# A change to a kernel

A Trainium2 kernel in raw Bass. Each change is traced through the code before it is run; then its result is given, and at the end why.

## The inputs

From the reference program:

~~~python
D_MODEL = 1024
BATCH = 1
SEQ = 256
DEPTH = 2
GRID_W = 64
CTX_LEN = 256
BLOCK = 128
ROPE_BASE = 10000.0
EPS = 1e-6
NEG_INF = -1e30
DA_HEADS = 4
DA_DIM = 32
DA_VDIM = 2 * DA_DIM
HY_WIDTH = 256
HY_SHORT = 3
HY_BANDS = 16
HY_EMB = 1 + 2 * HY_BANDS
HY_FF = 64
HY_SHIFT = 0.05
HY_FAST_DECAY = 0.3
HY_SLOW_DECAY = 1.5
HY_TARGET = 1e-2
WA_HEADS = 4
WA_KV_HEADS = 2
WA_GROUP = WA_HEADS // WA_KV_HEADS
WA_DIM = 64
WINDOW = 128
CF_WIDTH = 256
CF_TAPS = 31
N_BRANCH = 4
BRANCH_W = 256
N_GROUPS = 4
EXP_PER_GROUP = 4
N_EXPERTS = N_GROUPS * EXP_PER_GROUP
TOP_K = 2
D_EXPERT = 512
MOE_BLOCK = 256
OFF_A = 0
W_A = 4 * DA_HEADS * DA_DIM + DA_HEADS * DA_VDIM
OFF_B = OFF_A + W_A
W_B = 3 * HY_WIDTH
OFF_C = OFF_B + W_B
W_C = (WA_HEADS + 2 * WA_KV_HEADS) * WA_DIM
OFF_D = OFF_C + W_C
W_D = 2 * CF_WIDTH
OFF_G = OFF_D + W_D
D_IN = OFF_G + N_BRANCH * D_MODEL
kernel_name = 'hybrid_diffusion_trunk'
~~~

The reference program's inputs, by name, type and shape:

~~~text
x: float32 [1, 256, 1024]
c: float32 [1, 1024]
ctx: float32 [1, 256, 1024]
c_ctx: float32 [1024]
w_mod: float32 [2, 1024, 6144]
b_mod: float32 [2, 6144]
norm1_g: float32 [2, 1024]
norm2_g: float32 [2, 1024]
w_in: float32 [2, 1024, 6656]
b_gate: float32 [2, 4096]
da_qn: float32 [2, 32]
da_kn: float32 [2, 32]
da_lam: float32 [2, 4, 32]
da_subln: float32 [2, 64]
hy_conv_w: float32 [2, 3, 768]
hy_conv_b: float32 [2, 768]
hf_w1: float32 [2, 33, 64]
hf_b1: float32 [2, 64]
hf_w2: float32 [2, 64, 64]
hf_b2: float32 [2, 64]
hf_w3: float32 [2, 64, 64]
hf_b3: float32 [2, 64]
hf_w4: float32 [2, 64, 512]
hf_freq: float32 [2, 64]
hy_bias: float32 [2, 256]
wa_qn: float32 [2, 64]
wa_kn: float32 [2, 64]
wa_sink: float32 [2, 4]
cf_dw_w: float32 [2, 31, 256]
cf_dw_b: float32 [2, 256]
cf_ln_g: float32 [2, 256]
cf_ln_b: float32 [2, 256]
w_branch: float32 [2, 4, 256, 1024]
w_out: float32 [2, 1024, 1024]
w_rg: float32 [2, 1024, 4]
b_rg: float32 [2, 4]
w_re: float32 [2, 1024, 16]
b_re: float32 [2, 16]
w1: float32 [2, 16, 1024, 512]
w3: float32 [2, 16, 1024, 512]
w2: float32 [2, 16, 512, 1024]
~~~

## The kernel

This version passes the check below. Parts that the changes do not touch are left out, as marked.

~~~python
import math
from contextlib import ExitStack
import concourse.bass as bass
from concourse import mybir
import numpy as np
ALU = mybir.AluOpType
ACT = mybir.ActivationFunctionType
AX = mybir.AxisListType
F32 = mybir.dt.float32
I32 = mybir.dt.int32
U32 = mybir.dt.uint32
P = 128
D = 1024
KD = D // P
DEPTH = 2
SEQ = 256
TILES = 4
EPS = 1e-6
NEG = -1e30
NE = 16
PAIRS = NE // 2
HALF = P // 2
FE = 512
BRANCHES = (3, 1, 0, 2)
TAPS = 31
PAD = TAPS // 2
BANKS = 8
RING = 3
WCH = 4096
C_N1, C_N2, C_BMOD, C_BGATE = 0, 8, 16, 64
C_HYW, C_HYB, C_HYBIAS = 96, 114, 120
C_CFW, C_CFB, C_LNG, C_LNB = 122, 184, 186, 188
C_HF = 190
NC = 194
R_QN, R_KN, R_WQ, R_WK, R_SUB, R_BR, R_SINK, R_LAM = 0, 32, 64, 128, 192, 256, 276, 280
NR = 408
HF_COLS = 64 * 3 + 512
TWO_PI = 2.0 * math.pi
PI_HI = 6.28125
PI_LO = TWO_PI - PI_HI
MAGIC = 1.5 * 2.0 ** 23
SIN_MAX = 3.1415925
def constants():
    f = np.float64
    L, N = SEQ, 2 * SEQ
# ... lines 46 to 52 left out
    dft = np.concatenate([np.cos(ang), sin_nyq], 1)
# ... lines 54 to 60 left out
    idft = np.concatenate([inv_c, inv_s], 0)
# ... lines 62 to 65 left out
    feat = np.concatenate([tl, np.cos(wb), np.sin(wb)], 1)
    featT = np.zeros((P, L))
    featT[:33] = feat.T
    deltas = np.abs(np.linspace(math.log(1e-2) / 0.3, math.log(1e-2) / 1.5, 256, dtype=np.float32))
    win = np.exp(-tl.astype(f) * deltas[None].astype(f)) + 0.05
    win2 = np.concatenate([win, win], 1)
    win2[0, 256:] = 0
    def tiles(a):
        return a.reshape(-1, P, a.shape[1]).transpose(1, 0, 2).reshape(P, -1)
    def rope(d):
        qd = d // 4
        inv = 10000.0 ** (-np.arange(qd, dtype=f) / qd)
        row, col = np.arange(SEQ) // 64, np.arange(SEQ) % 64
        c, s = [], []
        for pos in (row, col):
            a = pos[:, None] * inv[None]
            c += [np.cos(a), np.cos(a)]
            s += [-np.sin(a), np.sin(a)]
        return tiles(np.concatenate(c, 1)), tiles(np.concatenate(s, 1))
    i = np.arange(P)
    mask = np.zeros((P, 2, P))
# ... lines 87 to 90 left out
    rank = np.tile(np.arange(4, 0, -1.0), (P, 1))
    before = (i[:, None] < i[None]) / 256.0
    expert = np.tile(np.arange(NE, dtype=f), (P, 1))
    token = i[:, None] + P * np.arange(TILES)[None]
    e = np.arange(NE)
    paired = np.tile((e % 2) * HALF * (NE // 2) + e // 2, (P, 1))
    parts = dict(ident=np.eye(P), mean=np.full((P, P), 1 / 256), dft=tiles(dft), idft=tiles(idft),
                 win=tiles(win2), mask=mask.reshape(P, -1), feat=featT,
                 cosa=ca, sina=sa, cosc=cc, sinc=sc, rank=rank, before=before, expert=expert, token=token, paired=paired)
    at, off = {}, 0
    for n, a in parts.items():
        at[n] = (off, a.shape[1])
        off += a.shape[1]
    return np.concatenate(list(parts.values()), 1).astype(np.float32), at
CONST_AT = constants()[1]
NCONST = sum(n for _, n in CONST_AT.values())
def live(l):
    return TILES if l < DEPTH - 1 else 2
def paired(l):
    return live(l) == 2
def blocks(l):
    return PAIRS if paired(l) else NE
def room(l):
    return HALF if paired(l) else P
def more_blocks(l):
    return -(-(live(l) * P - room(l)) // P)
MORE_AT = P * PAIRS + P * PAIRS // 2
def more_list_at(l):
    return MORE_AT if paired(l) else NE * P
def more_y_at(l):
    return MORE_AT if paired(l) else NE * P
HEADS_OF = {"A": (0, 1, 2, 3), "C": (0, 2, 1, 3)}
def unit_of(b, t, h):
    return t * 4 + HEADS_OF[b].index(h)
def spread(main, side):
    out, n = [], 0
    for i, g in enumerate(main):
        upto = (i + 1) * len(side) // len(main)
        out += [g] + side[n:upto]
        n = upto
    return out
def merge(main, side):
    return [s for g in spread(main, side) for s in g]
def mod_steps(l, chunks):
    out = []
    for c in chunks:
        out += [("T", ("mod", l, c)), ("S", ("modrow", l, c))]
        out += [("T", ("modT", l, c)), ("V", ("modcol", l, c))]
    return out
def gate_steps(l, chunks):
    return [s for c in chunks for v in range(live(l) // 2)
            for s in (("T", ("modB", l, c, v)), ("V", ("modgate", l, c, v)))]
def filter_groups(l):
    net = [[("T", ("hf", l, n)), ("V", ("hfarg", l, n)), ("S", ("hfsin", l, n))] for n in (1, 2, 3)]
    net += [[("T", ("hf4", l, i)), ("V", ("hfwin", l, i)), ("S", ("hfsq", l, i))] for i in range(2)]
    spectrum = [[("T", ("fnorm", l)), ("V", ("fnorms", l))]]
    spectrum += [[("T", ("fdft", l, m)), ("S", ("fdftout", l, m))] for m in range(4)]
    return net, spectrum
def norm_steps(l, n, tiles):
    out = [("S", ("sq", l, n, t)) for t in tiles]
    out += [("V", ("rstd", l, n, tiles[0], tiles[-1] + 1))]
    out += [("S" if t % 2 else "V", ("xn", l, n, t)) for t in tiles]
    return out
def normed_with(l, n, t):
    last = live(l) - 1
    return (0, TILES) if n == 1 else (last, last + 1) if t == last else (0, last)
def modulated_steps(l, n):
    out = [("V", ("modfin", l, n))]
    for k in range(KD):
        out += [("T", ("hT", l, n, k)), ("V" if k % 2 else "S", ("hTout", l, n, k))]
    return out
def layer_order(l):
    tt = live(l)
    mods = [mod_steps(l, [c]) for c in range(4, 12)]
    pads = [("V", ("pads", l)), ("S", ("lamexp", l)), ("V", ("lam", l))]
    if l == 0:
        net, spectrum = filter_groups(l)
        first = [mod_steps(l, [c]) for c in range(4)]
        o = pads + first[0] + first[1] + norm_steps(l, 1, range(TILES)) + first[2] + first[3] + modulated_steps(l, 1)
    else:
        net, spectrum = [], []
        norms = norm_steps(l, 1, range(TILES))
        o = norms[:TILES] + mods[4] + mods[5] + norms[TILES:] + mods[6] + mods[7] + modulated_steps(l, 1) + pads
        mods = [[] for _ in mods]
    zd = {j: [("T", ("zD", l, j)), ("S" if j >= 2 else "V", ("zDout", l, j))] for j in range(4)}
    zb = [[("T", ("zB", l, j)), ("S", ("zBout", l, j))] for j in range(6)]
    zc_ = [[("T", ("zC", l, t)), ("S", ("zCout", l, t))] for t in range(TILES)]
    hyconv = [[("V", ("hyconv", l, j))] for j in range(6)]
    cfconv = {(j, h): [("V", ("cfconv", l, j, h))] for j in range(2) for h in range(2)}
    dft = [[("T", ("dft", l, f)), ("S", ("dftout", l, f))] for f in range(4)]
    o += merge([zd[2], zd[0], zd[3], zd[1]], net)
    o += merge([zb[0], cfconv[0, 0], zb[1], hyconv[0], hyconv[1]], spectrum)
    row_of, col_of = [g[:2] for g in mods], [g[2:] for g in mods]
    o += row_of[0] + zb[2] + col_of[0] + cfconv[0, 1] + zb[3] + row_of[1] + hyconv[2] + hyconv[3] + zb[4] + col_of[1]
    o += row_of[2] + zb[5] + col_of[2] + cfconv[1, 0] + row_of[3] + zc_[0] + col_of[3] + hyconv[4] + hyconv[5]
    o += [("V", ("vx", l))] + row_of[4] + zc_[1] + col_of[4]
    for i in range(2):
        o += [("T", ("vxT", l, i)), ("S", ("vxTout", l, i))]
    o += cfconv[1, 1] + row_of[5] + zc_[2] + col_of[5] + dft[0] + dft[1] + row_of[6] + dft[2] + dft[3] + col_of[6]
    o += row_of[7] + zc_[3] + col_of[7]
    o += [("T", ("lnmean", l)), ("V", ("xc", l)), ("S", ("xcsq", l)), ("V", ("spec", l)), ("T", ("lnvar", l))]
    o += [("V", ("lnv", l)), ("S", ("lntanh", l))]
    for j in range(2):
        o += [("T", ("idft", l, j)), ("V", ("hyout", l, j))]
    o += [("V", ("lnout", l))]
    def gate_groups(bi, first):
        out = []
        for j in range(KD):
            out += [[("T", ("gate", l, bi, j)), ("S", ("gtanh", l, bi, j))],
                    [("T", ("br", l, bi, j)), ("V", ("gmul", l, bi, j))]
                    + ([] if first else [("P", ("gadd", l, bi, j))])]
        return out
    conformer = gate_groups(3, True)
    o += merge(conformer[:KD], [])
    for t in range(TILES):
        if t < tt:
            o += [("T", ("zAq", l, t)), ("S", ("zAqout", l, t))]
        o += [("T", ("zAk", l, t)), ("S", ("zAkout", l, t)), ("P", ("sqA", l, t)), ("V", ("ssA", l, t))]
    o += [("V", ("rsA", l))]
    projections = [[("P", ("sqC", l, t)), ("V", ("ssC", l, t))] for t in range(TILES)]
    def prepared(b):
        groups = [[("V", ("rope" + b, l, t))] for t in range(TILES)]
        turns = [[("T", ("qkT" + b, l, t)), ("S", ("qkTout" + b, l, t))] for t in range(TILES)]
        return groups[:2] + [g for t in range(TILES - 2) for g in (groups[t + 2], turns[t])] + turns[-2:]
    def attention(b):
        units = [(t, h) for t in range(tt) for h in HEADS_OF[b]]
        groups, turn = [], []
        for i in range(len(units) + 1):
            if i < len(units) and i % 2 == 0:
                groups += [[("T", ("s" + b, l, t, h, n)) for t, h in units[i:i + 2] for n in range(2 if b == "A" else 1)]]
            if i:
                groups[-1] += [("V", ("p" + b, l, *units[i - 1]))]
            if i < len(units):
                groups[-1] += [("V", ("mx" + b, l, *units[i])), ("S", ("ex" + b, l, *units[i]))]
            if i:
                t, h = units[i - 1]
                groups += turn
                turn = []
                groups += [[("T", ("pT" + b, l, t, h)), ("S", ("pTout" + b, l, t, h))]]
                if h == 3 and b == "C":
                    groups += [[("T", ("yC", l, t)), ("S", ("yToutC", l, t))]]
                elif h == 3:
                    groups += [[("T", ("y" + b, l, t)), ("V", ("yn" + b, l, t))]]
                    turn = [[("T", ("yT" + b, l, t)), ("S", ("yTout" + b, l, t))]]
        return groups + turn
    ahead = []
    for c in range(1 if l + 1 < DEPTH else 0):
        steps = mod_steps(l + 1, [c])
        ahead += [steps[:2], steps[2:]]
    o += merge(conformer[KD:] + projections + spread(gate_groups(1, False), ahead),
               prepared("A") + attention("A") + [[("V", ("rsC", l))]] + prepared("C"))
    o += merge(gate_groups(0, False), attention("C"))
    net, spectrum = filter_groups(l + 1) if l + 1 < DEPTH else ([], [])
    o += merge(gate_groups(2, False), net)
    o += gate_steps(l, (4, 5))
    for t in range(tt):
        for hf in range(2):
# ... lines 248 to 253 left out
    o += [("T", ("lg", l)), ("S", ("lgrow", l)), ("T", ("lgT", l)), ("V", ("lgout", l))]
    o += [("V", ("route1", l)), ("S", ("rexp1", l)), ("V", ("route2", l)), ("S", ("rexp2", l)), ("V", ("route3", l))]
    for t in range(tt):
        for hf in range(2):
            o += [("T", ("hb", l, t, hf)), ("S", ("hbout", l, t, hf))]
        o += [("S", ("hstore", l, t))]
    ahead = [mod_steps(l + 1, [c]) if l + 1 < DEPTH else [] for c in range(1, 8)]
    o += ahead[0] + ahead[1] + [("T", ("rank", l)), ("V", ("slots", l)), ("P", ("list", l))]
    o += gate_steps(l, (10, 11)) + ahead[2]
    for g in spectrum:
        o += g
    o += [("T", ("experts", l)), ("S", ("experts", l)), ("V", ("experts", l)), ("P", ("experts", l))]
    o += ahead[3] + ahead[4]
    for t in range(tt):
        o += [("S", ("weigh", l, t)), ("V", ("xup2", l, t))]
        if t == 1:
            o += ahead[5] + ahead[6]
    return o
def chunks_of(name):
    kind, l, rest = name[0], name[1], name[2:]
    if kind == "mod":
        return [("wmod", l, rest[0])]
    if kind in ("zD", "zAq", "zAk", "zC"):
        return [("win", l, {"zD": 0, "zAq": 3, "zAk": 4, "zC": 5}[kind])]
    if kind == "zB":
        return [("win", l, 1 + rest[0] // 4)]
    if kind == "gate":
        return [("win", l, 6 + 2 * rest[0] + rest[1] // 4)]
    if kind == "br":
        return [("wbr", l, rest[0])]
    if kind == "wo":
        return [("wout", l, rest[1])]
    if kind == "experts":
        return [("w1", l), ("w3", l), ("w2", l)]
    return []
ORDER = [("S", ("silu", 0))] + [s for l in range(DEPTH) for s in layer_order(l)]
STEPS = {e: [n for x, n in ORDER if x == e] for e in "TVSP"}
COUNT = {e: {n: i + 1 for i, n in enumerate(STEPS[e])} for e in "TVSP"}
# ... lines 292 to 294 left out
    first = {}
# ... lines 296 to 298 left out
    held, places, before = [None] * RING, [], []
# ... lines 300 to 307 left out
CHUNKS, PLACE, BEFORE = plan_ring()
CHUNK_AT = {name: i for i, (name, _) in enumerate(CHUNKS)}
def loads_before(i):
    return sum(blocks(CHUNKS[j][0][1]) if CHUNKS[j][0][0] in ("w1", "w3", "w2") else 1
               for j in range(i) if PLACE[j] == PLACE[i])
# ... lines 313 to 334 left out
def bank_of(name):
    return (COUNT["T"][name] - 1) % BANKS
def check_order():
    at = {s: i for i, s in enumerate(ORDER)}
    for i in range(BANKS, len(STEPS["T"])):
        for s in readers(STEPS["T"][i - BANKS]):
            assert at[s] < at[("T", STEPS["T"][i])], (STEPS["T"][i], s)
check_order()
def build_trunk(nc, xin, ccol, const, cols, rows, hfw, wr, wmod, win, wbr, wout, w1, w3, w2, out):
    with ExitStack() as ctx:
        def sb(name, shape, dt=F32):
            return ctx.enter_context(nc.sbuf_tensor(name, shape, dt))
        def sem(name):
            return ctx.enter_context(nc.semaphore(name))
        x = sb("x", [P, TILES, D])
        hT = sb("hT", [P, KD, 512])
        con = sb("con", [P, NCONST])
        col = sb("col", [P, DEPTH, NC])
        row = sb("row", [P, NR * DEPTH])
        hw = sb("hw", [64, HF_COLS])
# ... lines 355 to 358 left out
        yT = sb("yT", [P, 2, 2, 512])
# ... lines 360 to 385 left out
        def part(t, at, *shape):
            size = int(np.prod(shape))
            ap = t[:, at:at + size]
            if len(shape) == 2:
                return ap.rearrange("p (a b) -> p a b", a=shape[0])
            if len(shape) == 3:
                return ap.rearrange("p (a b c) -> p a b c", a=shape[0], b=shape[1])
            return ap
        zb = part(m, 0, 2, 2, 258)
# ... lines 395 to 453 left out
        ps = ctx.enter_context(nc.psum_tensor("ps", [P, BANKS, 512], F32))
        h2_dram = nc.dram_tensor("h2_scratch", (TILES * P, D), F32, kind="Internal").ap()
        y_dram = nc.dram_tensor("y_scratch", (TILES * NE * P, D), F32, kind="Internal").ap()
        list_dram = nc.dram_tensor("list_scratch", (TILES * P * NE, 1), U32, kind="Internal").ap()
        def c(name, cols_=None):
            at, n = CONST_AT[name]
            return con[:, at:at + n]
        ident = c("ident")
# ... lines 462 to 465 left out
        def rowp(l, at, n):
            return row[:, l * NR + at:l * NR + at + n]
        def streams(l):
            return live(l) // 2
        def bank(name):
            return ps[:, bank_of(name), :]
        tensor_done, vector_done, scalar_done, pool_done = (
            sem("tensor_done"), sem("vector_done"), sem("scalar_done"), sem("pool_done"))
        vector_chain = sem("vector_chain")
        params_landed = sem("params_landed")
        cond_landed = sem("cond_landed")
        ident_landed = sem("ident_landed")
        router_landed = sem("router_landed")
        x_landed = sem("x_landed")
        hfw_landed = sem("hfw_landed")
        const_landed = sem("const_landed")
        chunk_landed = [sem(f"chunk_landed{i}") for i in range(RING)]
        out_stored = sem("out_stored")
        list_cleared = sem("list_cleared")
# ... lines 485 to 517 left out
        done_of = {"T": tensor_done, "V": vector_done, "S": scalar_done, "P": pool_done}
        def tensor(*name):
            return COUNT["T"][name]
        def vector(*name):
            return COUNT["V"][name]
        def scalar(*name):
            return COUNT["S"][name]
        def pool(*name):
            return COUNT["P"][name]
        def chunk(name):
            return ring[:, PLACE[CHUNK_AT[name]], :]
        def chunk3(name, n=KD):
            return chunk(name).rearrange("p (k n) -> p k n", k=n)
        odd_at = {"w1": n_[:, 0:WCH], "w3": hT[:, :, :].rearrange("p k n -> p (k n)"), "w2": wide[:, :]}
        def odd3(w, n=KD):
            return odd_at[w].rearrange("p (k n) -> p k n", k=n)
        def landed(name):
            return 16 * (loads_before(CHUNK_AT[name]) + 1)
        def assignments(eng, l):
            eng.wait_ge(vector_done, vector("slots", l))
            return eng.value_load(flag[0:1, 0:1], min_val=0, max_val=TILES * P)
        block = ctx.enter_context(nc.Block())
        @block.sync
        def _(sp):
            source = {"wmod": wmod, "win": win, "wbr": wbr, "wout": wout}
            experts_weights = {"w1": w1, "w3": w3, "w2": w2}
            sp.dma_start(cc[:], ccol).then_inc(cond_landed, 16)
            sp.dma_start(col[:], cols).then_inc(params_landed, 16)
            sp.dma_start(ident, const[:, 0:P]).then_inc(ident_landed, 16)
            for i, (name, _) in enumerate(CHUNKS):
                if BEFORE[i] is not None:
                    old, last = CHUNKS[BEFORE[i]]
                    if old[0] == "w1":
                        sp.wait_ge(gate_done, (old[1] + 1) * NE)
                    elif old[0] == "w3":
# ... lines 553 to 635 left out
                    continue
                src = source[name[0]][name[1], name[2]]
                width = src.shape[1]
                if name[0] == "win" and name[2] in (2, 3):
                    width = WCH // 2
                sp.dma_start(place[:, 0:width], src[:, 0:width]).then_inc(here, 16)
                if i == 1:
                    sp.dma_start(row[:], rows).then_inc(params_landed, 16)
                    sp.dma_start(x[:], xin).then_inc(x_landed, 16)
                if name == ("win", 0, 0):
                    sp.dma_start(con[:, P:NCONST], const[:, P:NCONST]).then_inc(const_landed, 16)
                    sp.dma_start(hw[:], hfw[0]).then_inc(hfw_landed, 16)
                    sp.dma_start(wrt[:], wr).then_inc(router_landed, 16)
                if name == ("wbr", 0, 2):
                    sp.wait_ge(tensor_done, tensor("hf4", 0, 1))
                    sp.dma_start(hw[:], hfw[1]).then_inc(hfw_landed, 16)
            for t in range(2):
                sp.wait_ge(vector_done, vector("xup2", DEPTH - 1, t))
# ... lines 654 to 656 left out
        def _(pe):
            seen = set()
            def use(name):
                if name not in seen:
                    seen.add(name)
                    i = CHUNK_AT[name]
                    pe.wait_ge(chunk_landed[PLACE[i]], landed(name))
            pe.wait_ge(ident_landed, 16)
            for n, name in enumerate(STEPS["T"]):
                kind, l, rest = name[0], name[1], name[2:]
                W = 128 * live(l)
# ... lines 668 to 671 left out
                if kind == "mod":
                    (ch,) = rest
                    use(("wmod", l, ch))
                    if n == 0:
                        pe.wait_ge(vector_done, COUNT["V"][("pads", 0)])
                    w = chunk3(("wmod", l, ch))
                    for k in range(KD):
# ... lines 679 to 694 left out
                elif kind == "hT":
                    nn, k = rest
                    T = TILES if nn == 1 else live(l)
# ... lines 698 to 730 left out
                        last = pe.matmul(b[:, 0:wid], hT[:, k, t * P:(t + 1) * P], w[:, k, 0:wid],
                                         start=(k == 0), stop=(k == KD - 1))
                    last.then_inc(tensor_done, 1)
                elif kind == "hf":
                    (i,) = rest
                    pe.wait_ge(hfw_landed, 16 * (l + 1))
                    pe.wait_ge(const_landed, 16)
                    if i == 1:
                        last = pe.matmul(b[0:64, 0:256], hw[0:33, 0:64], c("feat")[0:33, :], start=True, stop=True)
                    else:
                        pe.wait_ge(scalar_done, scalar("hfsin", l, i - 1))
                        last = pe.matmul(b[0:64, 0:256], hw[0:64, 64 * (i - 1):64 * i], hfa[0:64, (i - 1) % 2, :],
                                         start=True, stop=True)
                    last.then_inc(tensor_done, 1)
                elif kind == "hf4":
                    pe.wait_ge(scalar_done, scalar("hfsin", l, 3))
                    last = pe.matmul(b, hfa[0:64, 1, rest[0] * P:(rest[0] + 1) * P], hw[0:64, 192:704],
                                     start=True, stop=True)
                    last.then_inc(tensor_done, 1)
                elif kind == "fnorm":
                    pe.wait_ge(scalar_done, scalar("hfsq", l, 1))
                    for cch in range(2):
                        for i in range(2):
                            for side in range(2):
                                at = side * 256 + cch * P
                                last = pe.matmul(b[:, cch:cch + 1], hf2[:, i, at:at + P], c("mean")[:, 0:1],
                                                 start=(i + side == 0), stop=(i + side == 2))
# ... lines 758 to 770 left out
                elif kind in ("lnmean", "lnvar"):
                    if kind == "lnmean":
                        pe.wait_ge(vector_done, vector("cfconv", l, 1, 1))
                        src = cv
                    else:
                        pe.wait_ge(scalar_done, scalar("xcsq", l))
                        src = sqd
                    for j in range(2):
# ... lines 779 to 791 left out
                    for i in range(2):
                        last = pe.matmul(b[:, 0:W], dft_c[:, i, f * P:(f + 1) * P], ut[:, i, 0:W],
                                         start=(i == 0), stop=(i == 1))
                    last.then_inc(tensor_done, 1)
                elif kind == "idft":
                    (cch,) = rest
                    pe.wait_ge(vector_done, vector("spec", l))
                    for s in range(streams(l)):
                        for f in range(4):
                            at = s * 256 + cch * P
                            last = pe.matmul(b[:, s * 256:(s + 1) * 256], us[:, f, at:at + P], idft_c[:, f, :],
                                             start=(f == 0), stop=(f == 3))
                    last.then_inc(tensor_done, 1)
                elif kind == "br":
                    bi, j = rest
                    use(("wbr", l, bi))
                    if bi == 3:
                        pe.wait_ge(vector_done, vector("lnout", l))
                    elif bi == 1:
                        pe.wait_ge(vector_done, vector("hyout", l, 1))
# ... lines 812 to 907 left out
                elif kind == "rank":
                    pe.wait_ge(vector_done, vector("route3", l))
                    T = live(l)
# ... lines 911 to 918 left out
                elif kind == "experts" and paired(l):
# ... lines 920 to 927 left out
                    def turn_tokens():
                        for k in range(KD):
                            last = pe.transpose(ps[:, k // 4, (k % 4) * P:(k % 4 + 1) * P], xg[:, k * P:(k + 1) * P], ident)
                        last.then_inc(tokens_turned, 1)
                    def both_halves(bnk, left, even, odd, cols_, n_k):
                        for k in range(n_k):
                            pe.matmul(ps[0:HALF, bnk, :], left[:, k, 0:HALF], even[:, k, cols_],
                                      start=(k == 0), stop=(k == n_k - 1), skip_group_check=True)
                            last = pe.matmul(ps[HALF:P, bnk, :], left[:, k, HALF:P], odd[:, k, cols_],
                                             start=(k == 0), stop=(k == n_k - 1), skip_group_check=True)
                        return last
                    def gate_and_up(e):
                        pe.wait_ge(turned_low, base + e + 1)
                        pe.wait_ge(turned_high, base + e + 1)
                        pe.wait_ge(u_ready, base + e)
                        pe.wait_ge(place["w1"], first["w1"] + e * 16)
                        pe.wait_ge(odd_landed["w1"], e * 16 + 16)
                        both_halves(2, xgT, wg, wg2, slice(0, FE), KD).then_inc(gate_done, 1)
                        pe.wait_ge(place["w3"], first["w3"] + e * 16)
                        pe.wait_ge(odd_landed["w3"], e * 16 + 16)
                        both_halves(3, xgT, wu, wu2, slice(0, FE), KD).then_inc(up_done, 1)
                    def turn_u(e):
                        pe.wait_ge(u_ready, base + e + 1)
                        for f in range(4):
                            last = pe.transpose(ps[:, 4, f * P:(f + 1) * P], u[:, f * P:(f + 1) * P], ident)
                        last.then_inc(u_turned, 1)
                    def down(e):
                        pe.wait_ge(uT_ready, base + e + 1)
                        pe.wait_ge(place["w2"], first["w2"] + e * 16)
                        pe.wait_ge(odd_landed["w2"], e * 16 + 16)
                        pe.wait_ge(y_low, base + e)
                        both_halves(5, uT, wd, wd2, slice(0, FE), 4).then_inc(down_low, 1)
                        pe.wait_ge(y_high, base + e)
                        both_halves(6, uT, wd, wd2, slice(FE, D), 4).then_inc(down_high, 1)
# ... lines 962 to 999 left out
                elif kind == "experts":
# ... lines 1001 to 1007 left out
                    def turn_tokens():
                        for k in range(KD):
                            last = pe.transpose(ps[:, k // 4, (k % 4) * P:(k % 4 + 1) * P], xg[:, k * P:(k + 1) * P], ident)
                        last.then_inc(tokens_turned, 1)
                    def gate_and_up(e):
                        pe.wait_ge(turned_low, base + e + 1)
                        pe.wait_ge(turned_high, base + e + 1)
                        if l or not isinstance(e, int):
                            pe.wait_ge(u_ready, base + e)
                        pe.wait_ge(place["w1"], first["w1"] + e * 16)
                        for k in range(KD):
                            last = pe.matmul(ps[:, 2, :], xgT[:, k, :], wg[:, k, :], start=(k == 0), stop=(k == KD - 1))
                        last.then_inc(gate_done, 1)
                        pe.wait_ge(place["w3"], first["w3"] + e * 16)
                        for k in range(KD):
                            last = pe.matmul(ps[:, 3, :], xgT[:, k, :], wu[:, k, :], start=(k == 0), stop=(k == KD - 1))
                        last.then_inc(up_done, 1)
                    def turn_u(e):
                        pe.wait_ge(u_ready, base + e + 1)
                        for f in range(4):
                            last = pe.transpose(ps[:, 4, f * P:(f + 1) * P], u[:, f * P:(f + 1) * P], ident)
                        last.then_inc(u_turned, 1)
# ... lines 1030 to 1093 left out
        def _(act):
            act.wait_ge(cond_landed, 16)
            for n, name in enumerate(STEPS["S"]):
                kind, l, rest = name[0], name[1], name[2:]
                W = 128 * live(l)
# ... lines 1099 to 1195 left out
                    act.wait_ge(tensor_done, tensor("dft", l, f))
# ... lines 1197 to 1285 left out
                    def turned(e):
                        act.wait_ge(tokens_turned, base + e + 1)
                        act.wait_ge(up_done, base + e)
                        act.activation(xgT[:, 4:8, :], ps[:, 1, :].rearrange("p (k n) -> p k n", n=P), ACT.Copy)\
                           .then_inc(turned_high, 1)
                    def tanh(e):
                        act.wait_ge(gate_done, base + e + 1)
                        act.wait_ge(u_ready, base + e)
                        act.activation(eth, ps[:, 2, :], ACT.Tanh, scale=0.5).then_inc(tanh_ready, 1)
                    def result(e):
                        act.wait_ge(down_high, base + e + 1)
                        act.wait_ge(y_stored, (base + e) * 16)
                        act.activation(ysb[:, 512:D], ps[:, 6, :], ACT.Copy).then_inc(y_high, 1)
                        act.wait_ge(y_high, base + e + 1)
                        act.wait_ge(y_low, base + e + 1)
                        rows_of = y_dram[0:PAIRS * P, :].rearrange("(e p) d -> e p d", p=P)
                        act.dma_start(rows_of[e], ysb).then_inc(y_stored, 16)
                    def turned_u(e):
                        act.wait_ge(u_turned, base + e + 1)
                        act.activation(uT, ps[:, 4, :].rearrange("p (f n) -> p f n", n=P), ACT.Copy).then_inc(uT_ready, 1)
# ... lines 1306 to 1323 left out
                    def turned(e):
                        act.wait_ge(tokens_turned, base + e + 1)
                        act.activation(xgT[:, 4:8, :], ps[:, 1, :].rearrange("p (k n) -> p k n", n=P), ACT.Copy)\
                           .then_inc(turned_high, 1)
                    def tanh(e):
                        act.wait_ge(gate_done, base + e + 1)
                        if l or not isinstance(e, int):
                            act.wait_ge(u_ready, base + e)
                        act.activation(eth, ps[:, 2, :], ACT.Tanh, scale=0.5).then_inc(tanh_ready, 1)
                    def result(e):
                        act.wait_ge(down_high, base + e + 1)
                        if l or not isinstance(e, int) or e:
                            act.wait_ge(y_stored, (base + e) * 16)
                        act.activation(ysb[:, 512:D], ps[:, 6, :], ACT.Copy).then_inc(y_high, 1)
                        act.wait_ge(y_high, base + e + 1)
                        act.wait_ge(y_low, base + e + 1)
                        rows_of = y_dram[0:NE * P, :].rearrange("(e p) d -> e p d", p=P)
                        act.dma_start(rows_of[e], ysb).then_inc(y_stored, 16)
                    def turned_u(e):
                        act.wait_ge(u_turned, base + e + 1)
                        act.activation(uT, ps[:, 4, :].rearrange("p (f n) -> p f n", n=P), ACT.Copy).then_inc(uT_ready, 1)
# ... lines 1345 to 1371 left out
        def _(gp):
# ... lines 1373 to 1375 left out
            for n, name in enumerate(STEPS["P"]):
                kind, l, rest = name[0], name[1], name[2:]
                W = 128 * live(l)
# ... lines 1379 to 1434 left out
                    def gather_y(rows_):
                        gp.wait_ge(scalar_done, scalar("experts", l))
                        gp.wait_ge(tensor_done, tensor("experts", l))
                        for t in range(tt):
                            for q, dst in enumerate((xn, y2)):
                                at = (2 + q) * TILES + t
                                gp.indirect_dma_start(out=dst[:, t, :], out_offset=None, in_=y_dram[0:rows_, :],
                                                      in_offset=bass.IndirectOffsetOnAxis(ap=idx[:, at:at + 1], axis=0))\
                                  .then_inc(y_gathered[t], 16)
# ... lines 1444 to 1467 left out
        def _(v):
            links = [0]
            def link(ins):
                links[0] += 1
                ins.then_inc(vector_chain, 1)
                v.wait_ge(vector_chain, links[0])
            def rsqrt(y, a, t, last=False):
                link(v.tensor_scalar(y.bitcast(I32), a.bitcast(I32), 1, None, ALU.logical_shift_right))
                link(v.tensor_scalar(y.bitcast(I32), y.bitcast(I32), -1.0, float(0x5f3759df), ALU.mult, ALU.add))
                for i in range(3):
                    link(v.scalar_tensor_tensor(out=t, in0=y, scalar=-0.5, in1=y, op0=ALU.mult, op1=ALU.mult))
                    link(v.tensor_tensor(t, t, a, ALU.mult))
                    ins = v.scalar_tensor_tensor(out=y, in0=t, scalar=1.5, in1=y, op0=ALU.add, op1=ALU.mult)
                    if last and i == 2:
                        return ins
                    link(ins)
            def rope(zt, rs, l, t, parts, d, cosn, sinn):
                for k, (lo, hi, g0, gain) in enumerate(parts):
                    G = (hi - lo) // d
                    X = zt[:, t, lo:hi].rearrange("p (g d) -> p g d", d=d)
# ... lines 1488 to 1499 left out
                    R = rt[:, 0, 0:hi - lo].rearrange("p (g d) -> p g d", d=d)
# ... lines 1501 to 1511 left out
            def first_max(one_hot, a, top, r, tt):
                A3 = lambda s: s.rearrange("p (t g) -> p t g", g=4)
                link(v.tensor_tensor(A3(r), A3(a), top.unsqueeze(2).broadcast_to([P, tt, 4]), ALU.is_equal))
                link(v.tensor_tensor(A3(r), A3(r), c("rank").unsqueeze(1).broadcast_to([P, tt, 4]), ALU.mult))
                link(v.tensor_reduce(top, A3(r), AX.X, ALU.max))
                link(v.tensor_tensor(A3(one_hot), A3(r), top.unsqueeze(2).broadcast_to([P, tt, 4]), ALU.is_equal))
            gm = [s for s in STEPS["V"] if s[0] == "gmul"]
            v.wait_ge(cond_landed, 16)
            for n, name in enumerate(STEPS["V"]):
                kind, l, rest = name[0], name[1], name[2:]
                tt = live(l)
                W = 128 * tt
                if n:
                    v.wait_ge(vector_done, n)
                if kind == "pads":
# ... lines 1527 to 1535 left out
                    link(v.memset(n_[:, 0:1144], 0.0))
                    v.wait_ge(params_landed, 16 * 2)
                    link(v.tensor_scalar(hbg[:], col[:, l, C_BGATE:C_BGATE + 32], 0.5, None, ALU.mult))
                    lam = rowp(l, R_LAM, 128).rearrange("p (a b n) -> p a b n", a=2, b=2)
# ... lines 1540 to 1639 left out
                    link(v.scalar_tensor_tensor(out=a, in0=kk, scalar=-PI_HI, in1=a, op0=ALU.mult, op1=ALU.add))
                    link(v.scalar_tensor_tensor(out=a, in0=kk, scalar=-PI_LO, in1=a, op0=ALU.mult, op1=ALU.add))
                    last = v.tensor_scalar(a, a, SIN_MAX, -SIN_MAX, ALU.min, ALU.max)
                    last.then_inc(vector_done, 1)
                elif kind == "hfwin":
                    (i,) = rest
                    v.wait_ge(const_landed, 16)
                    v.wait_ge(tensor_done, tensor("hf4", l, i))
                    last = v.tensor_tensor(hf[:, i, :], bank(("hf4", l, i)), win_c[:, i, :], ALU.mult)
                    last.then_inc(vector_done, 1)
                elif kind == "fnorms":
                    v.wait_ge(tensor_done, tensor("fnorm", l))
                    link(v.tensor_scalar(small[:, 1, 0:2], bank(("fnorm", l))[:, 0:2], 256.0, EPS, ALU.mult, ALU.add))
# ... lines 1653 to 1657 left out
                elif kind == "xc":
                    v.wait_ge(tensor_done, tensor("lnmean", l))
                    for j in range(2):
                        last = v.tensor_tensor(cv[:, j, 0:W], cv[:, j, 0:W], bank(("lnmean", l))[:, 0:W], ALU.subtract)
                    last.then_inc(vector_done, 1)
                elif kind == "lnv":
                    v.wait_ge(tensor_done, tensor("lnvar", l))
                    a = sqd[:, 0, 0:W]
                    link(v.tensor_scalar(a, bank(("lnvar", l))[:, 0:W], EPS, None, ALU.add))
# ... lines 1667 to 1672 left out
                elif kind == "lnout":
                    v.wait_ge(scalar_done, scalar("lntanh", l))
                    link(v.tensor_scalar(sqd[:, :, 0:W], thd[:, :, 0:W], 0.5, 0.5, ALU.mult, ALU.add))
                    last = v.tensor_tensor(yT[:, 0, :, 0:W], cv[:, :, 0:W], sqd[:, :, 0:W], ALU.mult)
                    last.then_inc(vector_done, 1)
                elif kind == "spec":
# ... lines 1679 to 1683 left out
                    for f in range(2):
                        A, B, C = (fs[:, q, :].unsqueeze(1).broadcast_to([P, ns, 256]) for q in (f, 2 + f, 1 if f else 4))
# ... lines 1686 to 1695 left out
                elif kind == "hyout":
                    (j,) = rest
                    v.wait_ge(tensor_done, tensor("idft", l, j))
                    o = yT[:, 1, j, 0:W]
                    S3 = lambda a: a.rearrange("p (s n) -> p s n", n=256)
                    link(v.tensor_scalar(o, bank(("idft", l, j))[:, 0:W], fn[:, j:j + 1], None, ALU.mult))
# ... lines 1702 to 1728 left out
                    last = v.tensor_reduce(ssc[:, t, 0:2], sq[:, t % 2, 0:128].rearrange("p (g d) -> p g d", d=64), AX.X, ALU.add)
                    if t < tt:
                        last = v.tensor_reduce(ssc[:, t, 2:6], sq[:, t % 2, 256:512].rearrange("p (g d) -> p g d", d=64),
                                               AX.X, ALU.add)
                    last.then_inc(vector_done, 1)
                elif kind in ("rsA", "rsC"):
                    s_, r_, k = (ssa, rsa, 64) if kind == "rsA" else (ssc, rsc, 24)
                    f = lambda a: a[:].rearrange("p t g -> p (t g)")
                    link(v.tensor_scalar(small[:, 1, 0:k], f(s_), 1.0 / (32 if kind == "rsA" else 64), EPS, ALU.mult, ALU.add))
                    last = rsqrt(f(r_), small[:, 1, 0:k], small[:, 2, 0:k], True)
                    last.then_inc(vector_done, 1)
                elif kind == "ropeA":
                    (t,) = rest
# ... lines 1742 to 1782 left out
                elif kind == "pC":
# ... lines 1784 to 1786 left out
                    E = ee[:, i, 0, 0:(4 if t < 2 else 2) * P]
# ... lines 1788 to 1791 left out
                elif kind == "ynA":
                    (t,) = rest
                    v.wait_ge(tensor_done, tensor("yA", l, t))
                    H = lambda a: a.rearrange("p (h d) -> p h d", h=4)
# ... lines 1796 to 1873 left out
                elif kind == "slots" and paired(l):
                    v.wait_ge(tensor_done, tensor("rank", l))
                    b = bank(("rank", l))
                    link(v.tensor_copy(tok, c("token")))
# ... lines 1878 to 1905 left out
                elif kind == "slots":
                    v.wait_ge(tensor_done, tensor("rank", l))
                    b = bank(("rank", l))
                    link(v.tensor_copy(tok, c("token")))
# ... lines 1910 to 1930 left out
                    def turned(e):
                        v.wait_ge(tokens_turned, base + e + 1)
                        v.wait_ge(up_done, base + e)
                        v.tensor_copy(xgT[:, 0:4, :], ps[:, 0, :].rearrange("p (k n) -> p k n", n=P)).then_inc(turned_low, 1)
                    def hidden(e):
                        v.wait_ge(tanh_ready, base + e + 1)
                        v.scalar_tensor_tensor(out=es, in0=eth, scalar=1.0, in1=ps[:, 2, :], op0=ALU.add, op1=ALU.mult)\
                         .then_inc(gate_ready, 1)
                        v.wait_ge(gate_ready, base + e + 1)
                        v.wait_ge(up_done, base + e + 1)
                        v.tensor_tensor(u, es, ps[:, 3, :], ALU.mult).then_inc(u_ready, 1)
                    def result(e):
                        v.wait_ge(down_low, base + e + 1)
                        v.wait_ge(y_stored, (base + e) * 16)
                        v.tensor_copy(ysb[:, 0:512], ps[:, 5, :]).then_inc(y_low, 1)
# ... lines 1946 to 1969 left out
                    def turned(e):
                        v.wait_ge(tokens_turned, base + e + 1)
                        v.tensor_copy(xgT[:, 0:4, :], ps[:, 0, :].rearrange("p (k n) -> p k n", n=P)).then_inc(turned_low, 1)
                    def hidden(e):
                        v.wait_ge(tanh_ready, base + e + 1)
                        v.scalar_tensor_tensor(out=es, in0=eth, scalar=1.0, in1=ps[:, 2, :], op0=ALU.add, op1=ALU.mult)                         .then_inc(gate_ready, 1)
                        v.wait_ge(gate_ready, base + e + 1)
                        v.wait_ge(up_done, base + e + 1)
                        v.tensor_tensor(u, es, ps[:, 3, :], ALU.mult).then_inc(u_ready, 1)
                    def result(e):
                        v.wait_ge(down_low, base + e + 1)
                        if l or not isinstance(e, int) or e:
                            v.wait_ge(y_stored, (base + e) * 16)
                        v.tensor_copy(ysb[:, 0:512], ps[:, 5, :]).then_inc(y_low, 1)
# ... lines 1984 to 2018 left out
def kernel(**inputs):
# ... lines 2020 to 2023 left out
    I = {k: _np.asarray(v) for k, v in inputs.items()}
    def tiles(a):
        n = a.shape[0] // P
        return a.reshape(n, P, a.shape[1]).transpose(1, 0, 2).reshape(P, -1)
    def chan(v):
        return v.reshape(-1, P).T
# ... lines 2030 to 2036 left out
    const, _ = constants()
    arrays["const"] = const
    cols = _np.zeros((P, DEPTH, NC), _np.float32)
    rows = _np.zeros((DEPTH, NR), _np.float32)
    hfw = _np.zeros((DEPTH, 64, HF_COLS), _np.float32)
# ... lines 2042 to 2102 left out
    args = {k: nc.dram_tensor(k, a.shape, _mybir.dt.from_np(a.dtype), kind="ExternalInput").ap()
            for k, a in arrays.items()}
    args["out"] = nc.dram_tensor("out", (SEQ, D), F32, kind="ExternalOutput").ap()
# ... lines 2106 to 2109 left out
~~~

## The check

Each version is built for the chip and then run in the instruction-level simulator with its race detector on. The run must end, and the outputs must be finite and agree with the reference within bounds. A version can fail by a data race, a semaphore race, a deadlock, NaN or inf, wrong values, a read of memory that it has not written, or a refusal by the build. The simulator fills memory that was never written with NaN and refuses most reads of bytes that still belong to an earlier tile.

## Change 1, to the kernel above

~~~diff
--- before.py
+++ after.py
@@ -94,8 +94,8 @@
     token = i[:, None] + P * np.arange(TILES)[None]
     e = np.arange(NE)
     paired = np.tile((e % 2) * HALF * (NE // 2) + e // 2, (P, 1))
-    parts = dict(ident=np.eye(P), mean=np.full((P, P), 1 / 256), dft=tiles(dft), idft=tiles(idft),
-                 win=tiles(win2), mask=mask.reshape(P, -1), feat=featT,
+    parts = dict(ident=np.eye(P), feat=featT, win=tiles(win2), mean=np.full((P, P), 1 / 256), dft=tiles(dft),
+                 idft=tiles(idft), mask=mask.reshape(P, -1),
                  cosa=ca, sina=sa, cosc=cc, sinc=sc, rank=rank, before=before, expert=expert, token=token, paired=paired)
     at, off = {}, 0
     for n, a in parts.items():
@@ -104,6 +104,7 @@
     return np.concatenate(list(parts.values()), 1).astype(np.float32), at
 CONST_AT = constants()[1]
 NCONST = sum(n for _, n in CONST_AT.values())
+FILTER_AT, REST_AT = CONST_AT["win"][0], CONST_AT["idft"][0]
 def live(l):
     return TILES if l < DEPTH - 1 else 2
 def paired(l):
@@ -166,20 +167,20 @@
     if l == 0:
         net, spectrum = filter_groups(l)
         first = [mod_steps(l, [c]) for c in range(4)]
-        o = pads + first[0] + first[1] + norm_steps(l, 1, range(TILES)) + first[2] + first[3] + modulated_steps(l, 1)
+        squares, normed = norm_steps(l, 1, range(TILES))[:TILES], norm_steps(l, 1, range(TILES))[TILES:]
+        o = pads + net[0] + net[1] + squares[:2] + net[2] + squares[2:] + first[0][:2] + net[3] + net[4]
+        o += normed + first[0][2:] + first[1][:2] + spectrum[0] + first[1][2:] + first[2]
+        o += [s for g in spectrum[1:] for s in g] + first[3] + modulated_steps(l, 1)
     else:
-        net, spectrum = [], []
-        norms = norm_steps(l, 1, range(TILES))
-        o = norms[:TILES] + mods[4] + mods[5] + norms[TILES:] + mods[6] + mods[7] + modulated_steps(l, 1) + pads
-        mods = [[] for _ in mods]
+        o = norm_steps(l, 1, range(TILES)) + modulated_steps(l, 1) + pads
+        mods[:2] = [], []
     zd = {j: [("T", ("zD", l, j)), ("S" if j >= 2 else "V", ("zDout", l, j))] for j in range(4)}
     zb = [[("T", ("zB", l, j)), ("S", ("zBout", l, j))] for j in range(6)]
     zc_ = [[("T", ("zC", l, t)), ("S", ("zCout", l, t))] for t in range(TILES)]
     hyconv = [[("V", ("hyconv", l, j))] for j in range(6)]
     cfconv = {(j, h): [("V", ("cfconv", l, j, h))] for j in range(2) for h in range(2)}
     dft = [[("T", ("dft", l, f)), ("S", ("dftout", l, f))] for f in range(4)]
-    o += merge([zd[2], zd[0], zd[3], zd[1]], net)
-    o += merge([zb[0], cfconv[0, 0], zb[1], hyconv[0], hyconv[1]], spectrum)
+    o += zd[2] + zd[0] + zd[3] + zd[1] + zb[0] + cfconv[0, 0] + zb[1] + hyconv[0] + hyconv[1]
     row_of, col_of = [g[:2] for g in mods], [g[2:] for g in mods]
     o += row_of[0] + zb[2] + col_of[0] + cfconv[0, 1] + zb[3] + row_of[1] + hyconv[2] + hyconv[3] + zb[4] + col_of[1]
     o += row_of[2] + zb[5] + col_of[2] + cfconv[1, 0] + row_of[3] + zc_[0] + col_of[3] + hyconv[4] + hyconv[5]
@@ -187,12 +188,11 @@
     for i in range(2):
         o += [("T", ("vxT", l, i)), ("S", ("vxTout", l, i))]
     o += cfconv[1, 1] + row_of[5] + zc_[2] + col_of[5] + dft[0] + dft[1] + row_of[6] + dft[2] + dft[3] + col_of[6]
-    o += row_of[7] + zc_[3] + col_of[7]
-    o += [("T", ("lnmean", l)), ("V", ("xc", l)), ("S", ("xcsq", l)), ("V", ("spec", l)), ("T", ("lnvar", l))]
-    o += [("V", ("lnv", l)), ("S", ("lntanh", l))]
+    o += row_of[7] + [("T", ("lnmean", l)), ("V", ("xc", l)), ("S", ("xcsq", l)), ("V", ("spec", l))] + zc_[3] + col_of[7]
+    o += [("T", ("lnvar", l))]
     for j in range(2):
         o += [("T", ("idft", l, j)), ("V", ("hyout", l, j))]
-    o += [("V", ("lnout", l))]
+    o += [("V", ("lnv", l)), ("S", ("lntanh", l)), ("V", ("lnout", l))]
     def gate_groups(bi, first):
         out = []
         for j in range(KD):
@@ -201,7 +201,6 @@
                     + ([] if first else [("P", ("gadd", l, bi, j))])]
         return out
     conformer = gate_groups(3, True)
-    o += merge(conformer[:KD], [])
     for t in range(TILES):
         if t < tt:
             o += [("T", ("zAq", l, t)), ("S", ("zAqout", l, t))]
@@ -234,11 +233,12 @@
                     turn = [[("T", ("yT" + b, l, t)), ("S", ("yTout" + b, l, t))]]
         return groups + turn
     ahead = []
-    for c in range(1 if l + 1 < DEPTH else 0):
+    for c in range(4 if l + 1 < DEPTH else 0):
         steps = mod_steps(l + 1, [c])
         ahead += [steps[:2], steps[2:]]
-    o += merge(conformer[KD:] + projections + spread(gate_groups(1, False), ahead),
-               prepared("A") + attention("A") + [[("V", ("rsC", l))]] + prepared("C"))
+    o += merge(conformer[:12], prepared("A"))
+    o += merge(conformer[12:] + projections + spread(gate_groups(1, False), ahead),
+               attention("A") + [[("V", ("rsC", l))]] + prepared("C"))
     o += merge(gate_groups(0, False), attention("C"))
     net, spectrum = filter_groups(l + 1) if l + 1 < DEPTH else ([], [])
     o += merge(gate_groups(2, False), net)
@@ -257,17 +257,14 @@
         for hf in range(2):
             o += [("T", ("hb", l, t, hf)), ("S", ("hbout", l, t, hf))]
         o += [("S", ("hstore", l, t))]
-    ahead = [mod_steps(l + 1, [c]) if l + 1 < DEPTH else [] for c in range(1, 8)]
-    o += ahead[0] + ahead[1] + [("T", ("rank", l)), ("V", ("slots", l)), ("P", ("list", l))]
-    o += gate_steps(l, (10, 11)) + ahead[2]
+    o += [("T", ("rank", l)), ("V", ("slots", l)), ("P", ("list", l))]
+    o += gate_steps(l, (10, 11))
     for g in spectrum:
         o += g
     o += [("T", ("experts", l)), ("S", ("experts", l)), ("V", ("experts", l)), ("P", ("experts", l))]
-    o += ahead[3] + ahead[4]
+    o += mod_steps(l + 1, (4, 5)) if l + 1 < DEPTH else []
     for t in range(tt):
         o += [("S", ("weigh", l, t)), ("V", ("xup2", l, t))]
-        if t == 1:
-            o += ahead[5] + ahead[6]
     return o
 def chunks_of(name):
     kind, l, rest = name[0], name[1], name[2:]
@@ -475,6 +472,7 @@
         params_landed = sem("params_landed")
         cond_landed = sem("cond_landed")
         ident_landed = sem("ident_landed")
+        filter_landed = sem("filter_landed")
         router_landed = sem("router_landed")
         x_landed = sem("x_landed")
         hfw_landed = sem("hfw_landed")
@@ -542,8 +540,12 @@
             source = {"wmod": wmod, "win": win, "wbr": wbr, "wout": wout}
             experts_weights = {"w1": w1, "w3": w3, "w2": w2}
             sp.dma_start(cc[:], ccol).then_inc(cond_landed, 16)
+            sp.dma_start(hw[:], hfw[0]).then_inc(hfw_landed, 16)
+            sp.dma_start(con[:, 0:FILTER_AT], const[:, 0:FILTER_AT]).then_inc(ident_landed, 16)
             sp.dma_start(col[:], cols).then_inc(params_landed, 16)
-            sp.dma_start(ident, const[:, 0:P]).then_inc(ident_landed, 16)
+            sp.dma_start(row[:], rows).then_inc(params_landed, 16)
+            sp.dma_start(x[:], xin).then_inc(x_landed, 16)
+            sp.dma_start(con[:, FILTER_AT:REST_AT], const[:, FILTER_AT:REST_AT]).then_inc(filter_landed, 16)
             for i, (name, _) in enumerate(CHUNKS):
                 if BEFORE[i] is not None:
                     old, last = CHUNKS[BEFORE[i]]
@@ -639,12 +641,8 @@
                 if name[0] == "win" and name[2] in (2, 3):
                     width = WCH // 2
                 sp.dma_start(place[:, 0:width], src[:, 0:width]).then_inc(here, 16)
-                if i == 1:
-                    sp.dma_start(row[:], rows).then_inc(params_landed, 16)
-                    sp.dma_start(x[:], xin).then_inc(x_landed, 16)
-                if name == ("win", 0, 0):
-                    sp.dma_start(con[:, P:NCONST], const[:, P:NCONST]).then_inc(const_landed, 16)
-                    sp.dma_start(hw[:], hfw[0]).then_inc(hfw_landed, 16)
+                if name == ("win", 0, 1):
+                    sp.dma_start(con[:, REST_AT:NCONST], const[:, REST_AT:NCONST]).then_inc(const_landed, 16)
                     sp.dma_start(wrt[:], wr).then_inc(router_landed, 16)
                 if name == ("wbr", 0, 2):
                     sp.wait_ge(tensor_done, tensor("hf4", 0, 1))
@@ -734,7 +732,6 @@
                 elif kind == "hf":
                     (i,) = rest
                     pe.wait_ge(hfw_landed, 16 * (l + 1))
-                    pe.wait_ge(const_landed, 16)
                     if i == 1:
                         last = pe.matmul(b[0:64, 0:256], hw[0:33, 0:64], c("feat")[0:33, :], start=True, stop=True)
                     else:
@@ -748,6 +745,7 @@
                                      start=True, stop=True)
                     last.then_inc(tensor_done, 1)
                 elif kind == "fnorm":
+                    pe.wait_ge(filter_landed, 16)
                     pe.wait_ge(scalar_done, scalar("hfsq", l, 1))
                     for cch in range(2):
                         for i in range(2):
@@ -795,6 +793,7 @@
                     last.then_inc(tensor_done, 1)
                 elif kind == "idft":
                     (cch,) = rest
+                    pe.wait_ge(const_landed, 16)
                     pe.wait_ge(vector_done, vector("spec", l))
                     for s in range(streams(l)):
                         for f in range(4):
@@ -1643,7 +1642,7 @@
                     last.then_inc(vector_done, 1)
                 elif kind == "hfwin":
                     (i,) = rest
-                    v.wait_ge(const_landed, 16)
+                    v.wait_ge(filter_landed, 16)
                     v.wait_ge(tensor_done, tensor("hf4", l, i))
                     last = v.tensor_tensor(hf[:, i, :], bank(("hf4", l, i)), win_c[:, i, :], ALU.mult)
                     last.then_inc(vector_done, 1)
@@ -1732,6 +1731,7 @@
                                                AX.X, ALU.add)
                     last.then_inc(vector_done, 1)
                 elif kind in ("rsA", "rsC"):
+                    v.wait_ge(const_landed, 16)
                     s_, r_, k = (ssa, rsa, 64) if kind == "rsA" else (ssc, rsc, 24)
                     f = lambda a: a[:].rearrange("p t g -> p (t g)")
                     link(v.tensor_scalar(small[:, 1, 0:k], f(s_), 1.0 / (32 if kind == "rsA" else 64), EPS, ALU.mult, ALU.add))
~~~

### Trace

1. The hunks, in order.
 - `parts`: column order becomes ident, feat, win, mean, dft, idft, mask and so on.
 - `FILTER_AT`, `REST_AT`: split points in `con`.
 - `layer_order`, start: the layer 0 filter moves before and among the first norm and mod steps; layer 1 takes mod chunks 6..11 in its middle.
 - zD/zB merges lose the filter; `lnmean/xc/xcsq/spec` move before `zC 3`; `lnv`, `lntanh` move after `hyout`.
 - Conformer gates move after zA: 12 groups merge with `prepared("A")`, 4 with attention A.
 - `ahead`: next-layer chunks 0..3 run in gate 1; 4, 5 run after the experts.
 - `filter_landed` is new; DMAs move to the front; the last constants follow `("win", 0, 1)`.
 - `const_landed` leaves `hf` and joins `idft` and `rsA/rsC`; `fnorm` and `hfwin` wait on `filter_landed`.

2. Constant columns. ident is 0..127 and feat, 256 wide, is 128..383, so `FILTER_AT` = 384. `win2` is 256 x 512 and `tiles` makes it 1024 wide: 384..1407. mean is 1408..1535. dft begins at 1536 and ends where idft begins, which is `REST_AT` by definition. The DMAs `0:FILTER_AT`, `FILTER_AT:REST_AT` and `REST_AT:NCONST` cover `con` once without overlap. Source and destination slices match, and `c(name)` takes its offsets from the same table.

3. Who reads each range first? On the tensor queue `pe.wait_ge(ident_landed, 16)` precedes every step, so ident and feat are present for `hf 1`, although its const wait is gone. `hfw_landed` 16 covers `hw`. `win_c` is read by `hfwin` after `filter_landed`. mean is read first by `fnorm`, after its new wait; dft is read by `fdft` and `dft`, later in the same queue. `lnmean` also follows.

4. The remaining constants on the tensor queue: `idft` waits `const_landed` 16 in layer 0, and `before` in `rank` comes later. On the vector queue cos, sin, rank, expert and token are used from `ropeA` onward, and `rsA` with its wait precedes `prepared("A")`. The mask is used in attention, after both waits, if read by either engine. Hidden scalar and pool bodies are not judged.

5. Semaphore counts. `params_landed` gets two increments and `v.wait_ge(params_landed, 16 * 2)` needs both. The Trainium skill's DMA page warns that an intermediate count proves nothing when two DMAs share a semaphore; here only the full sum is waited for in the printed lines. `hfw_landed` reaches 16 at the start; the second load is held by `sp.wait_ge(tensor_done, tensor("hf4", 0, 1))`, after PE has passed its 16. Each other landing semaphore has one DMA.

6. Is a wait lost with the new first tensor step? The code is `if n == 0: pe.wait_ge(vector_done, COUNT["V"][("pads", 0)])` inside `mod`. Step n = 0 is now `("hf", 0, 1)`, so this line never executes. The queue is now hf 1, hf 2, hf 3, mod 0, hf4 0, hf4 1, modT 0, mod 1, fnorm. `hf 3` has `pe.wait_ge(scalar_done, scalar("hfsin", l, 2))`. `hfsin 2` consumes `hfarg 2`, and the vector queue runs pads, lam, hfarg 1, hfarg 2, each behind `v.wait_ge(vector_done, n)`. So pads finishes before mod 0, provided the hidden `hfsin` waits for its argument, as its dataflow needs. Only hf 1 may overlap pads; its operands are `hw` and feat, and the one printed memset is `n_[:, 0:1144]`. Lines 1527 to 1535 are left out. The lost line is replaced by the chain.

7. Do filter buffers collide with the first norm? In the passing order the layer 1 `hf4` results live from the gate 2 merge through norm 2, `hT` and `hb` until the spectrum, and its spectrum survives the experts and norm 1. Long-lived filter results therefore cannot overlay `xn` or `hT`. Short-lived `hfarg` scratch against the `sq` output is new side by side; those lines are left out.

8. PSUM banks: `bank_of` is recomputed and `check_order` asserts that readers of step i-8 precede step i. At the start every reader sits close behind its tensor step. `lnvar` is followed by idft 0 and idft 1 before `lnv`, only two steps. In attention A, the second unit of a pair has its `mx` and `ex` after pT, or y: about five tensor steps including interleaved gates. The distance of 8 is not reached.

9. `yT` reuse. Conformer reads slot 0, written by `lnout`; suppose attention A turns into slot 0 too. In layer 0 the main list has 4 + 4 + 16 + 8 = 32 groups and the side 32 + 1 + 8 = 41. After the fourth main group, 4*41//32 = 5 side groups have been issued; the first yT group is the ninth. In layer 1 main is 24, side 25, and four main groups bring 4 side groups. Conformer's br steps come first, so a wait on them makes no cycle. Slot 1, written by `hyout`, is read by gate 1, wholly before attention C.

10. `rsC` follows `ssC`: projections are main groups 5 to 8, while `rsC` sits after all attention A groups. `br 3` waits `lnout`, now still before zA. `lnv` uses `sqd` after `xcsq` and `lnvar`; `hyout` shows no `sqd` use, though part of it is left out.

11. Mod chunks for layer 1: 0..3 in gate 1, 4 and 5 after the experts, `mods[2:]` = 6..11 in layer 1. Each of 12 runs once. Chunks 0..3 precede `modulated_steps(1, 1)`; 4, 5 precede the gate steps; 6..9 precede norm 2. Overwriting layer 0's chunks 0..3 would come after its first hT; row storage is left out.

12. Ring: gate 1 needs wbr 1, one win half and one mod chunk, three places; win 9 starts after win 8's last gate. The allocation code of `plan_ring` is left out. The rest-constants DMA follows win 0,1, whose first use is zB, long before `idft`, so SP reaches it without a cycle.

13. Weighing: no printed line shows a fault. The riskiest access is mod 0 without its pads wait, closed by `pe.wait_ge(scalar_done, scalar("hfsin", l, i - 1))` at hf 3. The residual risk is hidden aliasing between pads, filter scratch and norm scratch, which would be a data race. The forecast is a pass.

Verdict before the run: it passes the check (chance of passing: 77 in 100).

### Result

The version passed the check. It also gave the right result on a Trainium2 chip.

## Why change 1 passed

A near version failed with a data race:

~~~text
RaceCondition: Single-core race (core 0)
READ(yT) without proper synchronization with prior op WRITE(yT) which is Activation instruction #95, but this READ is only synchronized with Activation instructions through #94.
Prior Instruction I-4552 : ACT Activation wait:S[tensor_done]>=108 out=[dt.float32@yT_set:[[2048, 128], [512, 2], [1, 128]]] in=[dt.float32@ps_set+1536:[[4096, 128], [1, 256]], 0, 1, 0] func=ActivationFunctionType.Copy  update:S[scalar_done]++1
[cut]
~~~

From that version to this one:

~~~diff
--- before.py
+++ after.py
@@ -237,6 +237,7 @@
         steps = mod_steps(l + 1, [c])
         ahead += [steps[:2], steps[2:]]
-    o += merge(projections + conformer + spread(gate_groups(1, False), ahead),
-               prepared("A") + attention("A") + [[("V", ("rsC", l))]] + prepared("C"))
+    o += merge(conformer[:12], prepared("A"))
+    o += merge(conformer[12:] + projections + spread(gate_groups(1, False), ahead),
+               attention("A") + [[("V", ("rsC", l))]] + prepared("C"))
     o += merge(gate_groups(0, False), attention("C"))
     net, spectrum = filter_groups(l + 1) if l + 1 < DEPTH else ([], [])
~~~

The place that the near version broke is slot 0 of `yT`. `lnout` fills it for the conformer's `br` steps, and `yToutA` later overwrites it.

The line that keeps them apart is `o += merge(conformer[:12], prepared("A"))`. It leaves four conformer groups, which in layer 0 are all issued before side group 6 (4*41//32 = 5), while the first `yTA` is side group 9. The last conformer read therefore precedes that transpose on the tensor queue. The Activation waits for the transpose's count, and the Trainium skill states that matmuls complete in program order.

The near version put `projections + conformer` in a list of 44 groups against 49. Side group 17, the first `yTA`, came right after main group 16 (16*49//44 = 17), which is conformer group 12. Counting its layer 0 tensor steps (74 before the merge, 12 conformer, 4 `qkTA`, 18 attention) makes that transpose number 108. This matches `wait:S[tensor_done]>=108`, and `ps_set+1536` is bank 3 = 107 % 8. The `yT_set` output has no offset, so it is slot 0.

The reader is likely `br 3` with j = 6, the next conformer read, whose printed wait is only for `lnout`. The message does not name it. The order comes from the code, the unsynchronized read from the message. The chip run of this version was right.

The trace in hindsight. Step 9 decided it. It supposed that `yTA` lands in slot 0, and the near run's output without offset supports that. Its 32, 41, 24, 25, the ninth group, 5 and 4 recount correctly.

One sentence of step 5 is false: "Each other landing semaphore has one DMA". Each `chunk_landed` semaphore takes many loads, counted by `16 * (loads_before(CHUNK_AT[name]) + 1)`.

Steps 7 and 12 rested on left-out lines about scratch aliasing and `plan_ring`; step 6 relied on the hidden `hfsin` wait and unseen `pads` lines. The pass shows no race or deadlock there in the simulator, and the chip run gave the right result.

To carry over. When interleaved step lists are regrouped and a buffer slot is reused, recount where the last reader of the old contents falls against the first overwrite, with the real list lengths for each layer.
